# Hybrid layer: RWKV-style recurrence, causal pooling, stick-breaking attention, gated output projection

A Trainium2 kernel in Tile, and a series of changes to it. Each change is traced through the code, then its result is given.

The kernel normalises x, projects it tile by tile through w_in, runs six recurrence pairs, six attention pairs and four pooling groups, and projects the gated results through w_out. Wide products are split into high and low F32R parts and accumulated by `three`, which calls `pump` between matmuls so that generator tasks emit their own work when the model in `Pace` says their inputs are ready. Data order between the engines comes from tracked tile dependences; `Pace` only chooses the order in which instructions are emitted. PSUM is shared by tags "pj", "g" and "c" with 2, 3 and 3 banks. The SBUF pools take 9.75 KiB per partition in cp, 64 in hp, 24 in wp, 32 in yp, 25.03 in rp, 20 in ap and 28.94 in tp, 203.7 KiB in all, where the Trainium skill (SBUF — State Buffer) gives about 208 usable.

## The inputs

The reference program's inputs, by name, type and shape:

~~~text
x: float32 [1, 512, 2048]
norm_g: float32 [1, 2048]
w_in: float32 [1, 2048, 7296]
mu_a: float32 [1, 3200]
w_up: float32 [1, 64, 768]
w0: float32 [1, 768]
a_up: float32 [1, 64, 768]
a0: float32 [1, 768]
k_k: float32 [1, 768]
k_a: float32 [1, 768]
r_k: float32 [1, 12, 64]
gn_g: float32 [1, 768]
gn_b: float32 [1, 768]
pool_w: float32 [1, 4, 128, 128]
pool_scale: float32 [1, 512]
qn_g: float32 [1, 64]
kn_g: float32 [1, 64]
w_out: float32 [1, 2048, 2048]
~~~

## The kernel

This version passes the check below.

~~~python
import math
from contextlib import ExitStack
import concourse.bass as bass
import concourse.tile as tile
from concourse import mybir
from concourse._compat import with_exitstack
F32 = mybir.dt.float32
F32R = mybir.dt.float32r
AF = mybir.ActivationFunctionType
ALU = mybir.AluOpType
P = 128
D = 2048
T = 512
HD = 64
C = 64
NC_ = T // C
KT = D // P
NPAIR = 6
NPOOL = 4
WINDOWS = (2, 4, 8, 16)
RMS_EPS = 1e-6
GN_EPS = 64e-5
V_G = 0
V_MU = 16
V_W0 = 41
V_A0 = 47
V_KK = 53
V_KA = 59
V_RK = 65
V_GNG = 71
V_GNB = 77
V_PS = 83
V_QN = 87
V_KN = 88
NV = 89
K_ID = 0
K_ONE = 128
K_STRICT = 256
K_INCL = 320
K_ICNT = 384
K_UNIT = 448
NK = 449
NFIRST = 3
BANKS = {"pj": 2, "g": 3, "c": 3}
MARGIN = 1.5
TIGHT = 0.05
AHEAD = 300
EVACUATE = 25
DL = 4.0
def tile_order():
    tiles = [("wdad", 0)]
    for p in range(NPAIR):
        tiles += [("k", p), ("r", p), ("v", p), ("ga", p)]
        tiles += [("cq", p), ("ck", p), ("cv", p), ("cg", p)]
    for g in range(NPOOL):
        tiles += [("pu", g), ("pg", g)]
    return tiles
def tile_column(kind, i):
    rw, dec, pool = 768, 64, 512
    a_cols = 4 * rw + 2 * dec
    base = {
        "r": 0, "k": rw, "v": 2 * rw, "ga": 3 * rw, "wdad": 4 * rw,
        "pu": a_cols, "pg": a_cols + pool,
        "cq": a_cols + 2 * pool, "ck": a_cols + 2 * pool + rw,
        "cv": a_cols + 2 * pool + 2 * rw, "cg": a_cols + 2 * pool + 3 * rw,
    }[kind]
    return base + i * P
TILES = tile_order()
TILE_INDEX = {t: n for n, t in enumerate(TILES)}
MU_TILES = [t for t in TILES if t[0] in ("wdad", "k", "r", "v", "ga")]
MU_INDEX = {t: n for n, t in enumerate(MU_TILES)}
Y_TILE = {("a", i): i for i in range(6)} | {("b", i): 6 + i for i in range(4)} | {("c", i): 10 + i for i in range(6)}
class Pace:
    def __init__(self):
        self.now = 0.0
        self.ready = {}
        self.read = {}
        self.busy = {"dve": [], "act": [], "pool": []}
        self.slots = {}
        self.queue = 0.0
    @staticmethod
    def key(a):
        return a.tensor.name if hasattr(a, "tensor") else a.name
    @staticmethod
    def free(a):
        n = 1
        for e in a.shape[1:]:
            n *= e
        return n
    def place(self, eng, at, cost):
        q = self.busy[eng]
        i, t = 0, at
        for i, (b, e) in enumerate(q):
            if e <= t:
                continue
            if t + cost <= b:
                q.insert(i, (t, t + cost))
                break
            t = e
        else:
            q.append((t, t + cost))
        del q[:-80]
        return t + cost
    def cost(self, eng, f, out, ins):
        n = self.free(out)
        if eng == "act":
            return 0.2 + n * 0.00083
        if eng == "pool":
            if f in ("memset", "affine_select"):
                return 0.05 + n * 0.0011
            return 0.08 + n * (0.0028 if f == "tensor_scalar" else 0.0033)
        if f in ("tensor_scalar", "tensor_copy", "memset") and not any(self.key(a) in self.read_psum for a in ins):
            n *= 0.5
        return 0.065 + n * 0.00104
    read_psum = frozenset()
    def record(self, eng, f, out, ins):
        at = self.now
        for a in ins:
            at = max(at, self.ready.get(self.key(a), 0.0))
        end = self.place(eng, at, self.cost(eng, f, out, ins))
        self.ready[self.key(out)] = end + 0.12
        for a in ins:
            k = self.key(a)
            self.read[k] = max(self.read.get(k, 0.0), end)
    def matmul(self, out, lhsT, rhs):
        n = self.free(rhs)
        m = self.free(lhsT)
        if rhs.dtype == F32R:
            c = max(n / 2400.0, m * 0.00083)
        else:
            c = max(4 * max(n, 64) / 2400.0, 0.1) * (0.6 if m <= 64 or rhs.shape[0] <= 64 else 1.0)
        self.now += c + 0.004
        self.ready[self.key(out)] = self.now + 0.28
    def transfer(self, out, src):
        at = max(self.now, self.ready.get(self.key(src), 0.0))
        if at < self.now + 1.0:
            at = self.queue = max(at, self.queue) + 0.45
        self.ready[self.key(out)] = at + DL
    def bank(self, tag, bufs, nm):
        q = self.slots.setdefault(tag, [])
        if len(q) >= bufs:
            q.remove(min(q, key=lambda k: self.read.get(k, 1e9)))
        q.append(nm)
    def bank_at(self, tag, bufs):
        q = self.slots.get(tag, [])
        if len(q) < bufs:
            return 0.0
        return min(self.read.get(k, 1e9) for k in q)
class Timed:
    def __init__(self, engine, eng, pace):
        self.engine, self.eng, self.pace = engine, eng, pace
    def __getattr__(self, f):
        call = getattr(self.engine, f)
        if f == "preload_act_table_set":
            return call
        def issue(*args, **kw):
            aps = [a for a in list(args) + list(kw.values()) if hasattr(a, "shape")]
            out = kw["out"] if "out" in kw else args[0]
            ins = [a for a in aps if a is not out]
            if f != "memset":
                self.pace.record(self.eng, f, out, ins)
            return call(*args, **kw)
        return issue
@with_exitstack
def hybrid_trunk_kernel(ctx: ExitStack, tc: tile.TileContext, x, xT, w_in, w_out, vecs, consts, up_w, pool_w, out, tap=None):
    nc = tc.nc
    pace = Pace()
    pe = nc.tensor
    dve, act, pool = Timed(nc.vector, "dve", pace), Timed(nc.scalar, "act", pace), Timed(nc.gpsimd, "pool", pace)
    def dma(out, in_, queue=nc.sync):
        pace.transfer(out, in_)
        queue.dma_start(out=out, in_=in_)
    cp = ctx.enter_context(tc.tile_pool(name="cp", bufs=1))
    hp = ctx.enter_context(tc.tile_pool(name="hp", bufs=1))
    wp = ctx.enter_context(tc.tile_pool(name="wp", bufs=2))
    yp = ctx.enter_context(tc.tile_pool(name="yp", bufs=1))
    rp = ctx.enter_context(tc.tile_pool(name="rp", bufs=1))
    ap = ctx.enter_context(tc.tile_pool(name="ap", bufs=1))
    tp = ctx.enter_context(tc.tile_pool(name="tp", bufs=14))
    dr = ctx.enter_context(tc.tile_pool(name="dr", bufs=2, space=bass.MemoryType.DRAM))
    ps = ctx.enter_context(tc.tile_pool(name="ps", bufs=1, space=bass.MemoryType.PSUM))
    uid = [0]
    def name(s):
        uid[0] += 1
        return f"{s}_{uid[0]}"
    TW = T + 16
    def tmpr(s="tr"):
        return tp.tile([P, TW], F32R, tag="t", name=name(s))[:, 0:T]
    def tmp(s="t", cols=T):
        return tp.tile([P, TW], F32, tag="t", name=name(s))[:, 0:cols]
    def bank(tag, s):
        t = ps.tile([P, 512], F32, tag=tag, bufs=BANKS[tag], name=name(s))
        pace.bank(tag, BANKS[tag], Pace.key(t))
        return t
    def pj():
        return bank("pj", "pj")
    def gb(s="g"):
        return bank("g", s)
    def cb(s="c"):
        return bank("c", s)
    vec = cp.tile([P, NV], F32, name="vec")
    dma(out=vec, in_=vecs)
    kon = cp.tile([P, NK], F32, name="kon")
    ident = kon[:, K_ID:K_ID + P]
    bone = kon[:, K_ONE:K_ONE + P]
    strict = kon[:, K_STRICT:K_STRICT + C]
    incl = kon[:, K_INCL:K_INCL + C]
    unit = kon[:, K_UNIT:K_UNIT + 1]
    ones_c = cp.tile([P, P], F32, name="ones_c")
    dve.memset(ones_c, 1.0 / D)
    bone_r = cp.tile([P, P], F32R, name="bone_r")
    bmean_r = cp.tile([P, P], F32R, name="bmean_r")
    biases = cp.tile([P, 4], F32, name="biases")
    for i, b in enumerate((RMS_EPS, GN_EPS, -0.5, 0.0)):
        dve.memset(biases[:, i:i + 1], b)
    eps_rms, eps_gn, neg_half = biases[:, 0:1], biases[:, 1:2], biases[:, 2:3]
    nvec = cp.tile([P, 14], F32, name="nvec")
    def load_constants():
        dma(out=kon, in_=consts)
        dve.tensor_copy(out=bone_r, in_=bone)
        dve.tensor_scalar(bmean_r, bone, 1.0 / HD, None, ALU.mult)
        dve.tensor_scalar(nvec[:, 0:12], vec[:, V_W0:V_W0 + 12], -1.0, None, ALU.mult)
        dve.tensor_scalar(nvec[:, 12:13], vec[:, V_QN:V_QN + 1], HD ** -0.5, None, ALU.mult)
    hh = [hp.tile([P, T], F32R, tag=f"hh{k}", name=f"hh{k}") for k in range(KT)]
    hl = [hp.tile([P, T], F32R, tag=f"hl{k}", name=f"hl{k}") for k in range(KT)]
    rstd = cp.tile([P, T], F32, name="rstd")
    ssum = [None]
    warm = ps.tile([P, 512], F32, tag="pj", bufs=BANKS["pj"], name="warm")
    for _ in range(11):
        pe.matmul(warm[:, 0:P], ones_c, ones_c, start=True, stop=True)
    xk = []
    raw0 = {}
    KQ = 4
    for pl, tag, parts in ((ap, "q2", 1), (ap, "k2", 1), (ap, "w3", 1), (rp, "bk", 2), (rp, "bkt", 2), (rp, "rx", 2),
                           (rp, "uv", 2), (rp, "amr", 3), (ap, "wt", 2)):
        xt = pl.tile([P, parts, T], F32, tag=tag, name=name("x"))
        k = len(xk)
        dma(out=xt, in_=xT[k:k + parts].rearrange("k p t -> p k t"))
        xk += [xt[:, i, :] for i in range(parts)]
        for n in range(NFIRST if len(xk) > 2 else 1):
            j = n if len(xk) > 2 else len(xk) - 1
            kq = 0 if len(xk) < 4 else (len(xk) - 1) // KQ
            if (kq, j) not in raw0:
                raw0[kq, j] = tmp("fr")
                dma(out=raw0[kq, j], in_=w_in[j, :, kq * KQ * P:(kq + 1) * KQ * P])
    def load_h(k):
        g = vec[:, V_G + k:V_G + k + 1]
        act.activation(hh[k], xk[k], AF.Copy, scale=g)
        dve.scalar_tensor_tensor(hl[k], xk[k], g, hh[k].bitcast(F32), ALU.mult, ALU.subtract)
        if ssum[0] is None:
            ssum[0] = tmp("ssum")
            act.activation(ssum[0], xk[k], AF.Square)
        else:
            sq = tmp("sq")
            act.activation(sq, xk[k], AF.Square)
            pool.tensor_tensor(ssum[0], ssum[0], sq, ALU.add)
    def newton_rsqrt(ms, eps, bias, t=None):
        y0 = tmp("y0")
        act.activation(y0, ms, AF.Ln, bias=bias)
        act.activation(y0, y0, AF.Exp, scale=-0.5)
        t = tmp("nt") if t is None else t
        dve.tensor_tensor(t, y0, y0, ALU.mult)
        dve.scalar_tensor_tensor(t, ms, eps, t, ALU.add, ALU.mult)
        dve.tensor_scalar(t, t, -0.5, 1.5, ALU.mult, ALU.add)
        return y0, t
    def emit_rstd():
        ms = gb("ms")
        pe.matmul(ms, ones_c, ssum[0], start=True, stop=True)
        y0, t = newton_rsqrt(ms, RMS_EPS, eps_rms)
        dve.tensor_tensor(rstd, y0, t, ALU.mult)
    tasks = []
    def mm(o, lhsT, rhs, start=True, stop=True):
        pe.matmul(o, lhsT, rhs, start=start, stop=stop)
        pace.matmul(o, lhsT, rhs)
    def transpose(o, src):
        pe.transpose(o, src, ident)
        pace.now += 0.11
        pace.ready[Pace.key(o)] = pace.now + 0.28
    def need(*tiles, tag=None, margin=MARGIN):
        def at():
            t = max([pace.ready.get(Pace.key(a), 0.0) for a in tiles] + [0.0])
            return margin + (max(t, pace.bank_at(tag, BANKS[tag])) if tag else t)
        return at
    def soon(*tiles):
        return need(*tiles, margin=-1.5)
    def spawn(gen):
        tasks.append([gen, lambda: 0.0])
    def pump(force=False):
        for t in list(tasks):
            while t in tasks and (force or t[1]() <= pace.now):
                try:
                    t[1] = next(t[0])
                except StopIteration:
                    tasks.remove(t)
                    break
                if t[1] is None:
                    t[1] = lambda: 0.0
                    break
    got = {}
    def split(src):
        h = tmpr("sh")[:, 0:src.shape[-1]]
        l = tmpr("sl")[:, 0:src.shape[-1]]
        act.copy(out=h, in_=src)
        dve.tensor_tensor(l, src, h.bitcast(F32), ALU.subtract)
        return h, l
    def block_sum(o, blocks, parts):
        mm(o, blocks, parts[0], True, False)
        mm(o, blocks, parts[1], False, True)
    HK = KT // 2
    def split_weights(src):
        raw = wp.tile([P, HK * P], F32, tag="raw", bufs=2, name=name("raw"))
        dma(out=raw, in_=src)
        wh = wp.tile([P, HK * P], F32R, tag="wh", name=name("wh"))
        wl = wp.tile([P, HK * P], F32R, tag="wl", name=name("wl"))
        act.copy(out=wh, in_=raw)
        dve.tensor_tensor(wl, raw, wh.bitcast(F32), ALU.subtract)
        return wh, wl
    def three(out_ps, ah, al, bh, bl, first, last):
        mm(out_ps, ah, bh, first, False)
        pump()
        mm(out_ps, ah, bl, False, False)
        pump()
        mm(out_ps, al, bh, False, last)
        pump()
    stream = []
    for n in range(NFIRST, len(TILES)):
        for half in range(2):
            stream.append(w_in[n, :, half * HK * P:(half + 1) * HK * P])
    first_out = len(stream)
    for n in range(4):
        for kk in range(KT // 2):
            stream.append(w_out[n, kk])
    fetched = {}
    def fetch(i):
        if i < len(stream) and i not in fetched:
            with tc.high_priority(offset=AHEAD if i > 1 else 60):
                fetched[i] = split_weights(stream[i])
    def weights(i):
        fetch(i)
        fetch(i + 1)
        return fetched.pop(i)
    def project(n):
        o = pj()
        for half in range(2):
            wh, wl = weights(2 * (n - NFIRST) + half)
            for j in range(HK):
                k = half * HK + j
                sl = slice(j * P, (j + 1) * P)
                three(o, wh[:, sl], wl[:, sl], hh[k], hl[k], k == 0, k == KT - 1)
        return o
    def scaled(o):
        u = tmp("u")
        with tc.high_priority(offset=EVACUATE):
            dve.tensor_tensor(u, o, rstd, ALU.mult)
        return u
    def shifted(o, n, dst=None):
        mu = vec[:, V_MU + MU_INDEX[TILES[n]]:V_MU + MU_INDEX[TILES[n]] + 1]
        u = tmp("u", T + 1)
        pool.memset(u[:, 0:1], 0.0)
        with tc.high_priority(offset=EVACUATE):
            dve.tensor_tensor(u[:, 1:], o, rstd, ALU.mult)
        d = tmp("d")
        pool.tensor_tensor(d, u[:, :T], u[:, 1:], ALU.subtract)
        s = dst if dst is not None else d
        dve.scalar_tensor_tensor(s, d, mu, u[:, 1:], ALU.mult, ALU.add)
        return s
    def sigmoid(src, bias=None, post=None):
        e = tmp("e")
        if bias is None:
            act.activation(e, src, AF.Exp, scale=-1.0)
        else:
            act.activation(e, src, AF.Exp, scale=-1.0, bias=bias)
        pool.tensor_scalar(e, e, 1e18, None, ALU.min)
        act.activation(e, e, AF.Ln, bias=1.0)
        if post is None:
            act.activation(e, e, AF.Exp, scale=-1.0)
        else:
            act.activation(e, e, AF.Exp, scale=-1.0, bias=post)
        return e
    yt = {}
    def ytile(branch, i):
        n = Y_TILE[(branch, i)]
        yt[n] = yp.tile([P, T], F32, tag=f"y{n}", name=f"y{n}")
        return yt[n]
    def scratch(slot, s):
        return yp.tile([P, T], F32, tag=f"y{6 + slot}", name=name(s))
    def silu_into(dst, src):
        s = sigmoid(src)
        pool.tensor_tensor(dst, src, s, ALU.mult)
    wd2 = cp.tile([P, T], F32R, name="wd2")
    ad2 = cp.tile([P, T], F32R, name="ad2")
    lo, hi = slice(0, HD), slice(HD, P)
    quad = ((0, lo, hi), (1, hi, lo))
    B = 32
    def rwkv(p):
        col = lambda v: vec[:, v + p:v + p + 1]
        while ("k", p) not in got or (p > 0 and not done.get(("mid", p - 1))):
            yield None
        ks = got.pop(("k", p))
        up = tmp("up", 2 * P)
        dma(out=up, in_=up_w[p])
        uph, upl = split(up)
        sq = tmp("sq")
        act.activation(sq, ks, AF.Square, scale=col(V_KK))
        sqp = split(sq)
        yield need(uph, upl, wd2, tag="g")
        dec = gb("dec")
        mm(dec, uph[:, 0:P], wd2, True, False)
        mm(dec, upl[lo, 0:P], wd2[lo, :], False, True)
        lam = sigmoid(dec, bias=nvec[:, p:p + 1], post=neg_half)
        yield need(ad2, tag="g")
        av = gb("av")
        mm(av, uph[:, P:2 * P], ad2, True, False)
        mm(av, upl[hi, P:2 * P], ad2[hi, :], False, True)
        a = sigmoid(av, bias=nvec[:, 6 + p:7 + p])
        yield need(*sqp, tag="g")
        ss = gb("ss")
        block_sum(ss, bone_r, sqp)
        rn = sq
        dve.tensor_scalar(rn, ss, 1e-24, None, ALU.max)
        act.activation(rn, rn, AF.Ln)
        act.activation(rn, rn, AF.Exp, scale=-0.5)
        c = tmp("c")
        for j in range(NC_):
            cj = slice(j * C, (j + 1) * C)
            dve.tensor_tensor_scan(c[:, cj], unit.to_broadcast([P, C]), lam[:, cj], 0.0, ALU.mult, ALU.add)
        e = tmp("E", NC_ * (C + 1)).rearrange("p (c t) -> p c t", c=NC_)
        pool.memset(e[:, :, 0:1], 1.0)
        c3 = c.rearrange("p (c t) -> p c t", t=C)
        act.activation(e[:, :, 1:], c3, AF.Exp, scale=-1.0)
        ei = lam
        act.activation(ei, c, AF.Exp)
        ei3 = ei.rearrange("p (c t) -> p c t", t=C)
        ec = rp.tile([P, NC_], F32, tag="ec", name=name("ec"))
        pool.tensor_copy(out=ec, in_=e[:, :, C])
        yield soon(rn)
        kkn = rn
        dve.scalar_tensor_tensor(kkn, ks, col(V_KK), rn, ALU.mult, ALU.mult)
        kk3 = kkn.rearrange("p (c t) -> p c t", t=C)
        ba = c
        dve.tensor_tensor(ba, kkn, a, ALU.mult)
        ba3 = ba.rearrange("p (c t) -> p c t", t=C)
        kp = a
        dve.tensor_scalar(a, a, 1.0, col(V_KA), ALU.subtract, ALU.mult)
        dve.scalar_tensor_tensor(kp, a, 1.0, ks, ALU.add, ALU.mult)
        kp3 = kp.rearrange("p (c t) -> p c t", t=C)
        while p > 0 and not done.get(("rwkv", p - 1)):
            yield None
        bk = rp.tile([P, NC_, 2, C], F32, tag="bk", name=name("bk"))
        amr = rp.tile([P, NC_, 3, C], F32, tag="amr", name=name("amr"))
        for h, s in ((0, lo), (1, hi)):
            dve.scalar_tensor_tensor(bk[s, :, h, :], ba3[s], -1.0, ei3[s], ALU.mult, ALU.mult)
            dve.tensor_tensor(bk[s, :, 1 - h, :], kp3[s], ei3[s], ALU.mult)
            dve.tensor_tensor(amr[s, :, h, :], kk3[s], e[s, :, 0:C], ALU.mult)
        while ("r", p) not in got:
            yield None
        rs = got.pop(("r", p))
        r3 = rs.rearrange("p (c t) -> p c t", t=C)
        dve.tensor_tensor(amr[:, :, 2, :], r3, e[:, :, 1:], ALU.mult)
        m1 = tmp("m1")
        dve.scalar_tensor_tensor(m1, rs, col(V_RK), kp, ALU.mult, ALU.mult)
        yield soon(rs)
        bkt = rp.tile([P, NC_, P], F32, tag="bkt", name=name("bkt"))
        rx = rp.tile([P, NC_, 2, C], F32, tag="rx", name=name("rx"))
        lt = rp.tile([P, NC_, C], F32, tag="lt", name=name("lt"))
        ms = strict.rearrange("p (o t) -> p o t", o=1)
        mi = incl.rearrange("p (o t) -> p o t", o=1)
        for half in range(2):
            cs = slice(4 * half, 4 * half + 4)
            for h, s, other in quad:
                yield need(*([amr, bk] if half == 0 and h == 0 else []), tag="g")
                g = gb("gm")
                for j in range(4):
                    cc = 4 * half + j
                    rhs = amr[s, cc, 0:3:2, :] if h == 0 else amr[s, cc, 1:3, :]
                    mm(g[:, j * P:(j + 1) * P], bk[s, cc, :, :], rhs)
                g4 = g.rearrange("p (c a t) -> p c a t", c=4, a=2)
                dve.tensor_tensor(lt[s, cs, :], g4[s, :, 0, :], ms[s].to_broadcast([HD, 4, C]), ALU.mult)
                dve.tensor_tensor(amr[other, cs, h, :], g4[other, :, 0, :], ms[other].to_broadcast([HD, 4, C]), ALU.mult)
                dve.tensor_tensor(rx[:, cs, h, :], g4[:, :, 1, :], mi.to_broadcast([P, 4, C]), ALU.mult)
        s1 = dr.tile([32, B, B], F32, tag="s1", name=name("s1"))
        s2 = dr.tile([32, B, B], F32, tag="s2", name=name("s2"))
        s1v = s1.rearrange("(c h b) s t -> s c h b t", h=2, b=2)
        s2v = s2.rearrange("(c h b) s t -> s c h b t", h=2, b=2)
        for h in range(2):
            for b in range(2):
                r0 = h * HD + b * B
                dma(out=s1v[:, :, h, b, :], in_=lt[r0:r0 + B, :, b * B:(b + 1) * B])
        for half in range(2):
            yield need(bk, tag="g")
            tr = gb("tr")
            for j in range(4):
                transpose(tr[:, j * P:(j + 1) * P], bk[:, 4 * half + j, :, :])
            act.copy(out=bkt[:, 4 * half:4 * half + 4, :], in_=tr.rearrange("p (c t) -> p c t", c=4))
        nblk = rp.tile([P, B, B], F32, tag="bk", name=name("nblk"))
        xblk = tmp("xblk", 8 * B).rearrange("p (i t) -> p i t", t=B)
        s1r = s1.rearrange("k (i g) t -> g k i t", g=4)
        s2r = s2.rearrange("k (i g) t -> g k i t", g=4)
        for r in range(4):
            dma(out=nblk[r * B:(r + 1) * B], in_=s1)
        dma(out=xblk, in_=s1r)
        yield soon(xblk)
        pr = tmp("pr")
        for j in range(1, B - 1):
            m = B - 1 - j
            ni = (j + 3) // 4
            prv = pr[:, :ni * m].rearrange("p (s t) -> p s t", t=m)
            dve.tensor_tensor(prv, xblk[:, 0:ni, j:j + 1].to_broadcast([P, ni, m]),
                              nblk[:, j:j + 1, j + 1:B].to_broadcast([P, ni, m]), ALU.mult)
            dve.tensor_tensor(xblk[:, 0:ni, j + 1:B], xblk[:, 0:ni, j + 1:B], prv, ALU.add)
            if j % 6 == 0:
                yield soon(xblk)
        for r in range(4):
            dve.memset(xblk.rearrange("p i t -> p (i t)")[r * B:(r + 1) * B, r:8 * B:B + 4], 1.0)
        dma(out=s2r, in_=xblk)
        for h in range(2):
            for b in range(2):
                r0 = h * HD + b * B
                dma(out=lt[r0:r0 + B, :, b * B:(b + 1) * B], in_=s2v[:, :, h, b, :])
        while ("v", p) not in got:
            yield None
        vs = got.pop(("v", p))
        m1p = split(m1)
        yield need(*m1p, tag="g")
        bn = gb("bn")
        block_sum(bn, bone_r, m1p)
        bv = scratch(0, "bv")
        dve.tensor_tensor(bv, bn, vs, ALU.mult)
        uv = rp.tile([P, NC_, 2, C], F32, tag="uv", name=name("uv"))
        yield need(vs, tag="g")
        vt = gb("vt")
        for j in range(4):
            transpose(vt[:, j * P:(j + 1) * P], vs[:, j * P:(j + 1) * P])
        vt4 = vt.rearrange("p (c h v) -> p c h v", c=4, h=2)
        for h, dst in ((0, hi), (1, lo)):
            for par, src in ((0, lo), (1, hi)):
                dve.tensor_copy(out=uv[dst, par::2, h, :], in_=vt4[src, :, h, :])
        yield soon(lt)
        xt = tmp("xt")
        dve.transpose(xt, lt.rearrange("p c t -> p (c t)"))
        xt3 = xt.rearrange("p (c t) -> p c t", t=C)
        yield need(xt, tag="g")
        q1 = gb("q1")
        w1 = tmp("w1", NC_ * B)
        for cc in range(NC_):
            for h in range(2):
                r0 = h * HD
                mm(q1[r0 + B:r0 + 2 * B, cc * B:(cc + 1) * B], lt[r0:r0 + B, cc, B:C], xt3[r0:r0 + B, cc, 0:B])
        for h in range(2):
            r0 = h * HD + B
            dve.tensor_copy(out=w1[r0:r0 + B, :], in_=q1[r0:r0 + B, :NC_ * B])
        yield need(w1, tag="g")
        q2 = gb("q2")
        for cc in range(NC_):
            for h in range(2):
                r0 = h * HD
                mm(q2[r0:r0 + B, cc * B:(cc + 1) * B], w1[r0 + B:r0 + C, cc * B:(cc + 1) * B], lt[r0 + B:r0 + C, cc, B:C])
        for h in range(2):
            r0 = h * HD
            dve.tensor_copy(out=lt[r0:r0 + B, :, B:C], in_=q2[r0:r0 + B, :NC_ * B].rearrange("p (c t) -> p c t", t=B))
        done[("mid", p)] = True
        y = scratch(1, "yc")
        for h, s, o in quad:
            pool.memset(uv[s, 0, h, :], 0.0)
        for cc in range(NC_):
            last = cc + 1 == NC_
            yield need(amr, uv, tag="c", margin=TIGHT)
            wps = cb("w")
            for h, s, o in quad:
                mm(wps[s, 0:C], amr[:, cc, h, :], uv[:, cc, h, :])
            wsb = rp.tile([P, C], F32, tag="wsb", bufs=2, name=name("wsb"))
            dve.tensor_copy(out=wsb, in_=wps[:, 0:C])
            if not last:
                se = rp.tile([P, C], F32, tag="se", bufs=2, name=name("se"))
                for h, s, o in quad:
                    dve.tensor_scalar(se[s, :], uv[s, cc, h, :], ec[s, cc:cc + 1], None, ALU.mult)
            yield need(wsb, lt, tag="c", margin=TIGHT)
            yps = cb("y")
            for h, s, o in quad:
                mm(yps[s, 0:C], uv[s, cc, h, :], amr[s, cc, 2, :], True, False)
            ups = cb("u")
            for h, s, o in quad:
                mm(ups[s, 0:C], lt[s, cc, :], wsb[s, :])
            for h, s, o in quad:
                dve.tensor_copy(out=uv[s, cc, h, :], in_=ups[s, 0:C])
            yield need(uv, tag=None if last else "c", margin=TIGHT + 0.1)
            if not last:
                sps = cb("s")
                for h, s, o in quad:
                    mm(sps[s, 0:C], bkt[:, cc, h * HD:(h + 1) * HD], uv[:, cc, h, :])
                for h, s, o in quad:
                    dve.scalar_tensor_tensor(uv[s, cc + 1, h, :], sps[s, 0:C], ec[s, cc:cc + 1], se[s, :], ALU.mult, ALU.add)
            for h, s, o in quad:
                mm(yps[s, 0:C], uv[:, cc, h, :], rx[:, cc, h, :], False, True)
            act.copy(out=y[:, cc * C:(cc + 1) * C], in_=yps[:, 0:C])
        done[("rwkv", p)] = True
        yp2 = split(y)
        yield need(*yp2, tag="g")
        mu = gb("mu")
        block_sum(mu, bmean_r, yp2)
        dve.tensor_tensor(y, y, mu, ALU.subtract)
        sq = tmp("sq")
        act.activation(sq, y, AF.Square)
        sqp = split(sq)
        yield need(*sqp, tag="g")
        var = gb("var")
        block_sum(var, bmean_r, sqp)
        act.activation(sq, var, AF.Ln, bias=eps_gn)
        act.activation(sq, sq, AF.Exp, scale=-0.5)
        dve.scalar_tensor_tensor(y, y, col(V_GNG), sq, ALU.mult, ALU.mult)
        dve.scalar_tensor_tensor(y, y, col(V_GNB), bv, ALU.add, ALU.add)
        gate = yt[Y_TILE[("a", p)]]
        dve.tensor_tensor(gate, y, gate, ALU.mult)
        done[("gn", p)] = True
    def attention(p):
        qk = []
        for kind, gain, slot in (("cq", nvec[:, 12:13], 2), ("ck", vec[:, V_KN:V_KN + 1], 3)):
            while (kind, p) not in got:
                yield None
            raw = got.pop((kind, p))
            dst = scratch(slot, kind)
            sq = tmp("qs")
            act.activation(sq, raw, AF.Square)
            sqp = split(sq)
            yield need(*sqp, tag="g")
            ms = gb("qm")
            block_sum(ms, bmean_r, sqp)
            y0, t = newton_rsqrt(ms, RMS_EPS, eps_rms, sq)
            dve.scalar_tensor_tensor(raw, raw, gain, y0, ALU.mult, ALU.mult)
            dve.tensor_tensor(dst, raw, t, ALU.mult)
            qk.append(dst)
        q, k = qk
        yield need(q, k)
        kr = tmpr("kr")
        act.copy(out=kr, in_=k)
        klo = tmpr("klo")
        dve.tensor_tensor(klo, k, kr.bitcast(F32), ALU.subtract)
        head = []
        for h in range(2):
            s = slice(h * HD, (h + 1) * HD)
            other = hi if h == 0 else lo
            q2 = ap.tile([P, T], F32R, tag="q2", name=name("q2"))
            k2 = ap.tile([P, T], F32R, tag="k2", name=name("k2"))
            act.copy(out=q2[s, :], in_=q[s, :])
            dve.tensor_tensor(q2[other, :], q[s, :], q2[s, :].bitcast(F32), ALU.subtract)
            dve.tensor_copy(out=k2[s, :], in_=kr[s, :])
            act.copy(out=k2[other, :], in_=k[s, :])
            blocks = {}
            for segs, width in ((((3, 0),), 512), (((2, 0), (0, 384)), 512), (((1, 0),), 256)):
                yield need(q2, k2, klo, tag="g")
                z = gb("z")
                for i, off in segs:
                    mm(z[:, off:off + (i + 1) * P], q2[:, i * P:(i + 1) * P], k2[:, 0:(i + 1) * P], True, False)
                    mm(z[:, off:off + (i + 1) * P], q2[s, i * P:(i + 1) * P], klo[s, 0:(i + 1) * P], False, True)
                zz = z[:, 0:width]
                n = ap.tile([P, 512], F32, tag="n", bufs=2, name=name("n"))
                n = n[:, 0:width]
                act.activation(n, zz, AF.Abs)
                act.activation(n, n, AF.Exp, scale=-1.0)
                act.activation(n, n, AF.Ln, bias=1.0)
                dve.scalar_tensor_tensor(n, zz, 0.0, n, ALU.max, ALU.add)
                d0 = segs[0][0] * P
                nd = len(segs)
                pat = [[0, nd], [-1, P]] if nd > 1 else [[-1, P]]
                diag = lambda t: t[:, d0:d0 + nd * P].rearrange("p (a t) -> p a t", a=nd) if nd > 1 else t[:, d0:d0 + P]
                pool.affine_select(out=diag(n), in_=diag(n), pattern=pat, compare_op=ALU.is_gt, fill=0.0, base=0, channel_multiplier=1)
                w = ap.tile([P, width], F32, tag=f"w{segs[0][0]}", name=name("w"))
                for i, off in segs:
                    sg = slice(off, off + (i + 1) * P)
                    dve.tensor_tensor_scan(w[:, sg][:, ::-1], unit.to_broadcast([P, (i + 1) * P]), n[:, sg][:, ::-1], 0.0, ALU.mult, ALU.add)
                dve.tensor_tensor(w, zz, w, ALU.subtract)
                pool.affine_select(out=diag(w), in_=diag(w), pattern=pat, compare_op=ALU.is_gt, fill=-1e5, base=0, channel_multiplier=1)
                act.activation(w, w, AF.Exp)
                for i, off in segs:
                    for j in range(i + 1):
                        blocks[(i, j)] = w[:, off + j * P:off + (j + 1) * P]
            head.append(blocks)
            if h == 0:
                while ("cv", p) not in got:
                    yield None
                vs = got.pop(("cv", p))
                yield need(vs, tag="g", margin=MARGIN + 2.0)
                vt = ap.tile([P, 4, P], F32, tag="vt", name=name("vt"))
                vps = gb("vps")
                for j in range(4):
                    transpose(vps[:, j * P:(j + 1) * P], vs[:, j * P:(j + 1) * P])
                act.copy(out=vt, in_=vps.rearrange("p (j c) -> p j c", j=4))
            wt = ap.tile([P, 1280], F32, tag="wt", name=name("wt"))
            pos = {}
            off = 0
            for js, width in (((0,), 512), ((1, 3), 512), ((2,), 256)):
                yield need(*blocks.values(), tag="g", margin=MARGIN + 2.0)
                tps = gb("wT")
                o2 = 0
                for j in js:
                    pos[j] = off + o2
                    for i in range(j, 4):
                        transpose(tps[:, o2:o2 + P], blocks[(i, j)])
                        o2 += P
                dst = wt[:, off:off + width]
                (dve.tensor_copy if js[0] != 1 else act.copy)(out=dst, in_=tps[:, 0:width])
                off += width
            yield need(wt, vt, tag="g")
            o = gb("o")
            for j in range(4):
                mm(o[s, j * P:T], vt[:, j, s], wt[:, pos[j]:pos[j] + T - j * P], j == 0, j == 3)
            while ("cg", p) not in got:
                yield None
            y = yt[Y_TILE[("c", p)]]
            dve.tensor_tensor(y[s, :], o[s, :], y[s, :], ALU.mult)
        done[("att", p)] = True
    def pooling(g):
        while ("pu", g) not in got:
            yield None
        u = got.pop(("pu", g))
        win = WINDOWS[g]
        pw = tmp("pw", P)
        dma(out=pw, in_=pool_w[g])
        cur = u
        span = 1
        while span < win:
            nxt = tmp("psum", 16 + T)
            pool.memset(nxt[:, 0:16], 0.0)
            dve.tensor_tensor(nxt[:, 16:], cur[:, 16:], cur[:, 16 - span:16 + T - span], ALU.add)
            cur = nxt
            span *= 2
        d = tmp("pd")
        dve.scalar_tensor_tensor(d, cur[:, 16:], 1.0 / win, u[:, 16:], ALU.mult, ALU.subtract)
        edge = tp.tile([P, 16], F32, tag="edge", bufs=1, name=name("edge"))
        dve.tensor_tensor(edge[:, 0:win], cur[:, 16:16 + win], kon[:, K_ICNT + g * 16:K_ICNT + g * 16 + win], ALU.mult)
        dve.tensor_tensor(d[:, 0:win], edge[:, 0:win], u[:, 16:16 + win], ALU.subtract)
        while ("pg", g) not in got or not done.get(("gn", NPAIR - 1)) or not done.get(("att", NPAIR - 1)):
            yield None
        yield need(d, pw, tag="g")
        o = gb("po")
        mm(o, pw, d)
        y = ytile("b", g)
        dve.scalar_tensor_tensor(y, o, vec[:, V_PS + g:V_PS + g + 1], got.pop(("pg", g)), ALU.mult, ALU.mult)
        done[("pool", g)] = True
    done = {}
    act.preload_act_table_set("natural_log_exp_and_others")
    def finish(n, o):
        kind, i = TILES[n]
        if kind == "wdad":
            wa = shifted(o, n)
            th = act.activation(wa[lo, :], wa[lo, :], AF.Tanh)
            with tc.issue_after(th.ins):
                act.preload_act_table_set("natural_log_exp_and_others")
            act.copy(out=wd2[lo, :], in_=wa[lo, :])
            dve.tensor_tensor(wd2[hi, :], wa[lo, :], wd2[lo, :].bitcast(F32), ALU.subtract)
            act.copy(out=ad2[hi, :], in_=wa[hi, :])
            dve.tensor_tensor(ad2[lo, :], wa[hi, :], ad2[hi, :].bitcast(F32), ALU.subtract)
        elif kind in ("k", "r", "v"):
            got[(kind, i)] = shifted(o, n)
        elif kind == "ga":
            silu_into(ytile("a", i), shifted(o, n))
        elif kind in ("cq", "ck", "cv"):
            got[(kind, i)] = scaled(o)
        elif kind == "cg":
            silu_into(ytile("c", i), scaled(o))
            got[(kind, i)] = True
        elif kind == "pu":
            u = tmp("pu", 16 + T)
            pool.memset(u[:, 0:16], 0.0)
            dve.tensor_tensor(u[:, 16:], o, rstd, ALU.mult)
            got[(kind, i)] = u
        else:
            u = scaled(o)
            silu_into(u, u)
            got[(kind, i)] = u
    first = [cb("first") for _ in range(NFIRST)]
    for kq in range(KT // KQ):
        parts = []
        for j in range(KQ):
            load_h(kq * KQ + j)
            if j < NFIRST:
                raw = raw0[kq, j]
                fh, fl = (yp.tile([P, T], F32R, tag=f"y{6 * (kq % 2) + 2 * j + i}", name=name("first")) for i in range(2))
                act.copy(out=fh, in_=raw)
                dve.tensor_tensor(fl, raw, fh.bitcast(F32), ALU.subtract)
                parts.append((fh, fl))
        for j in range(KQ):
            k = kq * KQ + j
            for n in range(NFIRST):
                sl = slice(j * P, (j + 1) * P)
                three(first[n], parts[n][0][:, sl], parts[n][1][:, sl], hh[k], hl[k], k == 0, k == KT - 1)
    load_constants()
    def begin():
        yield need(ssum[0], tag="g")
        emit_rstd()
        for n in range(NFIRST):
            finish(n, first[n])
    spawn(begin())
    for p in range(NPAIR):
        spawn(rwkv(p))
        spawn(attention(p))
    for g in range(NPOOL):
        spawn(pooling(g))
    for n in range(NFIRST, len(TILES)):
        finish(n, project(n))
    order = list(range(6)) + list(range(10, 16)) + list(range(6, 10))
    while len(tasks) > 1:
        pump(True)
    yh, yl = {}, {}
    def split_y(i):
        k = order[i]
        while 6 <= k < 10 and tasks:
            pump(True)
        yh[k] = hp.tile([P, T], F32R, tag=f"hh{i}", name=f"yh{k}")
        yl[k] = hp.tile([P, T], F32R, tag=f"hl{i}", name=f"yl{k}")
        act.copy(out=yh[k], in_=yt[k])
        dve.tensor_tensor(yl[k], yt[k], yh[k].bitcast(F32), ALU.subtract)
    tags = ("c",) * 3 + ("g",) * 3 + ("pj",) * 2
    used = 0
    for nb in range(4):
        accs = []
        for tb in range(4):
            accs.append(bank(tags[used % 8], "oacc"))
            used += 1
        for i2 in range(KT // 2):
            if nb == 0:
                split_y(2 * i2)
                split_y(2 * i2 + 1)
            wh, wl = weights(first_out + nb * (KT // 2) + i2)
            for tb in range(4):
                ts_ = slice(tb * P, (tb + 1) * P)
                for i in (2 * i2, 2 * i2 + 1):
                    k = order[i]
                    sl = slice((i % 2) * 512, (i % 2) * 512 + 512)
                    three(accs[tb], yh[k][:, ts_], yl[k][:, ts_], wh[:, sl], wl[:, sl], i == 0, i == KT - 1)
        for tb in range(4):
            xr = tmp("xr")
            dma(out=xr, in_=x[tb * P:(tb + 1) * P, nb * 512:(nb + 1) * 512])
            dve.tensor_tensor(xr, accs[tb], xr, ALU.add)
            dma(out=out[tb * P:(tb + 1) * P, nb * 512:(nb + 1) * 512], in_=xr)
    if tap is not None:
        for i in range(KT):
            dma(out=tap[i], in_=yt[i])
def _pack(inputs):
    import numpy as np
    f = {n: np.asarray(a) for n, a in inputs.items()}
    x = np.ascontiguousarray(f["x"][0])
    xT = np.ascontiguousarray(x.T).reshape(KT, P, T)
    w = f["w_in"][0]
    w_in = np.empty((len(TILES), P, KT, P), w.dtype)
    for n, (kind, i) in enumerate(TILES):
        c0 = tile_column(kind, i)
        w_in[n] = w[:, c0:c0 + P].reshape(KT, P, P).transpose(1, 0, 2)
    w_in = w_in.reshape(len(TILES), P, KT * P)
    order = list(range(6)) + list(range(10, 16)) + list(range(6, 10))
    wo = f["w_out"][0].reshape(KT, P, 4, 512)[order]
    w_out = np.ascontiguousarray(wo.reshape(KT // 2, 2, P, 4, 512).transpose(3, 0, 2, 1, 4)).reshape(4, KT // 2, P, 1024)
    vecs = np.zeros((P, NV), x.dtype)
    def put(at, v):
        v = np.asarray(v).reshape(-1, P)
        vecs[:, at:at + v.shape[0]] = v.T
    put(V_G, f["norm_g"][0])
    for n, (kind, i) in enumerate(MU_TILES):
        c0 = tile_column(kind, i)
        put(V_MU + n, f["mu_a"][0][c0:c0 + P])
    put(V_W0, f["w0"][0])
    put(V_A0, f["a0"][0])
    put(V_KK, f["k_k"][0])
    put(V_KA, f["k_a"][0])
    put(V_RK, f["r_k"][0])
    put(V_GNG, f["gn_g"][0])
    put(V_GNB, f["gn_b"][0])
    put(V_PS, f["pool_scale"][0])
    put(V_QN, np.tile(f["qn_g"][0], 2))
    put(V_KN, np.tile(f["kn_g"][0], 2))
    consts = np.zeros((P, NK), np.float32)
    i = np.arange(P)
    consts[:, K_ID:K_ID + P] = np.eye(P)
    consts[:, K_ONE:K_ONE + P] = (i[:, None] // HD) == (i[None, :] // HD)
    t = np.arange(C)
    consts[:, K_STRICT:K_STRICT + C] = (i[:, None] % C) < t[None, :]
    consts[:, K_INCL:K_INCL + C] = (i[:, None] % C) <= t[None, :]
    for g, win in enumerate(WINDOWS):
        consts[:, K_ICNT + 16 * g:K_ICNT + 16 * g + 16] = 1.0 / np.minimum(np.arange(1, 17), win)
    consts[:, K_UNIT] = 1.0
    ups = np.stack([np.tile(f[n][0], (2, 1)).reshape(P, NPAIR, P) for n in ("w_up", "a_up")], axis=2)
    up_w = ups.transpose(1, 0, 2, 3).reshape(NPAIR, P, 2 * P)
    return {
        "x": x, "xT": xT, "w_in": w_in, "w_out": w_out, "vecs": vecs, "consts": consts,
        "up_w": np.ascontiguousarray(up_w), "pool_w": np.ascontiguousarray(f["pool_w"][0]),
    }
def kernel(**inputs):
    import numpy as np
    import concourse.bacc as bacc
    from concourse.bass_utils import run_bass_kernel_spmd
    arrays = _pack(inputs)
    nc = bacc.Bacc("TRN2", target_bir_lowering=False, num_devices=1)
    args = {}
    for n, a in arrays.items():
        args[n] = nc.dram_tensor(f"in_{n}", a.shape, mybir.dt.from_np(a.dtype), kind="ExternalInput").ap()
    out = nc.dram_tensor("out_0", (T, D), F32, kind="ExternalOutput").ap()
    with tile.TileContext(nc) as tc:
        hybrid_trunk_kernel(tc, *args.values(), out)
    r = run_bass_kernel_spmd(nc, [{f"in_{n}": a for n, a in arrays.items()}], core_ids=[0])
    return np.asarray(r.results[0]["out_0"]).reshape(1, T, D)
~~~

## The check

Each version is built for the chip and then run in the instruction-level simulator with its race detector on. The run must end, and the outputs must be finite and agree with the reference within bounds. A version can fail by a data race (a PSUM bank conflict among them), a semaphore race, a deadlock, NaN or inf, wrong values, a read of memory that it has not written, or a refusal by the build. The simulator fills memory that was never written with NaN and refuses most reads of bytes that still belong to an earlier tile. Tile gives a tile its slot at its first write; tiles of one tag take their slots in the order in which the code first writes them, while other ready work may be reordered; a deadlock over slots is found when the kernel is built.

## Change 1, to the kernel above

~~~diff
--- before.py
+++ after.py
@@ -231,8 +231,8 @@
     xk = []
     raw0 = {}
     KQ = 4
-    for pl, tag, parts in ((ap, "q2", 1), (ap, "k2", 1), (ap, "w3", 1), (rp, "bk", 2), (rp, "bkt", 2), (rp, "rx", 2),
-                           (rp, "uv", 2), (rp, "amr", 3), (ap, "wt", 2)):
+    for pl, tag, parts in ((ap, "q2", 1), (ap, "k2", 1), (ap, "w30", 1), (rp, "bk", 2), (rp, "bkt", 2), (rp, "rx", 2),
+                           (rp, "uv", 2), (rp, "amr", 3), (ap, "w20", 1), (ap, "w21", 1)):
         xt = pl.tile([P, parts, T], F32, tag=tag, name=name("x"))
         k = len(xk)
         dma(out=xt, in_=xT[k:k + parts].rearrange("k p t -> p k t"))
@@ -406,12 +406,12 @@
         yield need(uph, upl, wd2, tag="g")
         dec = gb("dec")
         mm(dec, uph[:, 0:P], wd2, True, False)
-        mm(dec, upl[lo, 0:P], wd2[lo, :], False, True)
+        mm(dec, upl[:, 0:P], wd2, False, True)
         lam = sigmoid(dec, bias=nvec[:, p:p + 1], post=neg_half)
         yield need(ad2, tag="g")
         av = gb("av")
         mm(av, uph[:, P:2 * P], ad2, True, False)
-        mm(av, upl[hi, P:2 * P], ad2[hi, :], False, True)
+        mm(av, upl[:, P:2 * P], ad2, False, True)
         a = sigmoid(av, bias=nvec[:, 6 + p:7 + p])
         yield need(*sqp, tag="g")
         ss = gb("ss")
@@ -645,9 +645,12 @@
             dve.tensor_tensor(q2[other, :], q[s, :], q2[s, :].bitcast(F32), ALU.subtract)
             dve.tensor_copy(out=k2[s, :], in_=kr[s, :])
             act.copy(out=k2[other, :], in_=k[s, :])
+            kl2 = ap.tile([P, T], F32R, tag="kl2", name=name("kl2"))
+            pool.tensor_copy(out=kl2[s, :], in_=klo[s, :])
+            pool.tensor_copy(out=kl2[other, :], in_=klo[s, :])
             blocks = {}
             for segs, width in ((((3, 0),), 512), (((2, 0), (0, 384)), 512), (((1, 0),), 256)):
-                yield need(q2, k2, klo, tag="g")
+                yield need(q2, k2, kl2, tag="g")
                 z = gb("z")
                 for i, off in segs:
                     mm(z[:, off:off + (i + 1) * P], q2[:, i * P:(i + 1) * P], k2[:, 0:(i + 1) * P], True, False)
@@ -664,7 +667,7 @@
                 pat = [[0, nd], [-1, P]] if nd > 1 else [[-1, P]]
                 diag = lambda t: t[:, d0:d0 + nd * P].rearrange("p (a t) -> p a t", a=nd) if nd > 1 else t[:, d0:d0 + P]
                 pool.affine_select(out=diag(n), in_=diag(n), pattern=pat, compare_op=ALU.is_gt, fill=0.0, base=0, channel_multiplier=1)
-                w = ap.tile([P, width], F32, tag=f"w{segs[0][0]}", name=name("w"))
+                w = ap.tile([P, width], F32, tag=f"w{segs[0][0]}{h}", name=name("w"))
                 for i, off in segs:
                     sg = slice(off, off + (i + 1) * P)
                     dve.tensor_tensor_scan(w[:, sg][:, ::-1], unit.to_broadcast([P, (i + 1) * P]), n[:, sg][:, ::-1], 0.0, ALU.mult, ALU.add)
@@ -685,29 +688,32 @@
                 for j in range(4):
                     transpose(vps[:, j * P:(j + 1) * P], vs[:, j * P:(j + 1) * P])
                 act.copy(out=vt, in_=vps.rearrange("p (j c) -> p j c", j=4))
-            wt = ap.tile([P, 1280], F32, tag="wt", name=name("wt"))
-            pos = {}
-            off = 0
-            for js, width in (((0,), 512), ((1, 3), 512), ((2,), 256)):
-                yield need(*blocks.values(), tag="g", margin=MARGIN + 2.0)
+        o = None
+        for js, width in (((0,), 512), ((1, 3), 512), ((2,), 256)):
+            parts = []
+            for h in range(2):
+                yield need(*head[h].values(), tag="g", margin=MARGIN + 2.0)
                 tps = gb("wT")
-                o2 = 0
+                pos = {}
+                off = 0
                 for j in js:
-                    pos[j] = off + o2
+                    pos[j] = slice(off, off + T - j * P)
                     for i in range(j, 4):
-                        transpose(tps[:, o2:o2 + P], blocks[(i, j)])
-                        o2 += P
-                dst = wt[:, off:off + width]
-                (dve.tensor_copy if js[0] != 1 else act.copy)(out=dst, in_=tps[:, 0:width])
-                off += width
-            yield need(wt, vt, tag="g")
-            o = gb("o")
-            for j in range(4):
-                mm(o[s, j * P:T], vt[:, j, s], wt[:, pos[j]:pos[j] + T - j * P], j == 0, j == 3)
-            while ("cg", p) not in got:
-                yield None
-            y = yt[Y_TILE[("c", p)]]
-            dve.tensor_tensor(y[s, :], o[s, :], y[s, :], ALU.mult)
+                        transpose(tps[:, off:off + P], head[h][(i, j)])
+                        off += P
+                wt = tmp("wt", width)
+                (dve.tensor_copy if h == 0 else act.copy)(out=wt, in_=tps[:, 0:width])
+                parts.append(wt)
+            yield need(*parts, vt, tag="g" if o is None else None)
+            if o is None:
+                o = gb("o")
+            for j in js:
+                for h, s in ((0, lo), (1, hi)):
+                    mm(o[s, j * P:T], vt[:, j, s], parts[h][:, pos[j]], j == 0, j == 2)
+        while ("cg", p) not in got:
+            yield None
+        y = yt[Y_TILE[("c", p)]]
+        dve.tensor_tensor(y, o, y, ALU.mult)
         done[("att", p)] = True
     def pooling(g):
         while ("pu", g) not in got:
~~~

The change stages x in per-head w tiles, runs the low decay matmuls over all partitions, copies klo into kl2, and accumulates both heads' outputs in one bank o. Two things are to be checked: whether each partition half of o stays one group from j == 0 to j == 2 across its yields, and whether tags "g" and "t" always have a slot that can free while o and parts are held.

`o` is allocated once, and the rounds issue j = 0, 1, 3, 2 for each half. `j == 0` starts over columns 0:512 and `j == 2` comes last. Half `lo` is partitions 0-63 and `hi` 64-127. The Trainium skill (PSUM — Partial Sum Buffer) states that a starting matmul clears written bits only in its bank on the 32-partition quadrants it writes. The start for `hi` therefore leaves `lo` accumulating, and `y` reads `o` only after the loop.

Within a task every other "g" tile is filled and read between two yields, so a pair's `o` holds one bank of three and the others turn over; even the `o` of two pairs at once would leave one. `parts` holds two "t" tiles, freed by their round's matmuls; the last reads of `kr` and `klo` are emitted by then, so attention swaps two tiles for two.

Both heads' w tiles stay live under separate tags, 10 KiB instead of 5; kl2 adds 2 and the dropped "wt" returns 5, giving 205.7 of 208 KiB. `up_w` repeats in both halves, so the full low matmuls add only the genuine low-by-low product.

Verdict: it passes the check.

Result: the version passed the check.

## Change 2, on top of change 1

~~~diff
--- before.py
+++ after.py
@@ -654,7 +654,7 @@
                 z = gb("z")
                 for i, off in segs:
                     mm(z[:, off:off + (i + 1) * P], q2[:, i * P:(i + 1) * P], k2[:, 0:(i + 1) * P], True, False)
-                    mm(z[:, off:off + (i + 1) * P], q2[s, i * P:(i + 1) * P], klo[s, 0:(i + 1) * P], False, True)
+                    mm(z[:, off:off + (i + 1) * P], q2[:, i * P:(i + 1) * P], kl2[:, 0:(i + 1) * P], False, True)
                 zz = z[:, 0:width]
                 n = ap.tile([P, 512], F32, tag="n", bufs=2, name=name("n"))
                 n = n[:, 0:width]
~~~

The change makes the second score matmul of each segment contract all of q2 with kl2, where it took half s of q2 and klo. Two things are to be checked: whether both partition halves of kl2 hold the current head's klo before z is accumulated, and whether the added product of q2[other, :] with kl2 belongs in the score.

Inside `for h in range(2)`, two `pool.tensor_copy` lines fill `kl2[s, :]` and `kl2[other, :]` from `klo[s, :]`, 64 partitions each, 128 together. `klo` is finished before the loop, and the matmul's tracked read of `kl2` orders it after both copies. Tag "kl2" has one slot: head 1's copies wait for head 0's four `kl2` matmuls, which are emitted earlier and need nothing from head 1, so no circle forms.

`q2[s, :]` holds the rounded q and `q2[other, :]` the remainder q − rounded q. Both halves of `k2` hold the rounded k. The first matmul therefore gives q times rounded k. The second used to add rounded q times the remainder of k; over all partitions it also adds remainder times remainder. The two together hold all four products of the split q and k, and the added product is the one that was missing from the full score.

Output columns and the `True, False` and `False, True` flags are unchanged. `Pace.matmul` costs F32R by free sizes only, so the emission order is that of the version it starts from.

Verdict: it passes the check.

Result: the version passed the check.

## Change 3, to the kernel above

~~~diff
--- before.py
+++ after.py
@@ -406,7 +406,7 @@
         yield need(uph, upl, wd2, tag="g")
         dec = gb("dec")
         mm(dec, uph[:, 0:P], wd2, True, False)
-        mm(dec, upl[lo, 0:P], wd2[lo, :], False, True)
+        mm(dec, upl[:, 0:P], wd2, False, True)
         lam = sigmoid(dec, bias=nvec[:, p:p + 1], post=neg_half)
         yield need(ad2, tag="g")
         av = gb("av")
@@ -664,7 +664,7 @@
                 pat = [[0, nd], [-1, P]] if nd > 1 else [[-1, P]]
                 diag = lambda t: t[:, d0:d0 + nd * P].rearrange("p (a t) -> p a t", a=nd) if nd > 1 else t[:, d0:d0 + P]
                 pool.affine_select(out=diag(n), in_=diag(n), pattern=pat, compare_op=ALU.is_gt, fill=0.0, base=0, channel_multiplier=1)
-                w = ap.tile([P, width], F32, tag=f"w{segs[0][0]}", name=name("w"))
+                w = ap.tile([P, width], F32, tag=f"w{segs[0][0]}{h}", name=name("w"))
                 for i, off in segs:
                     sg = slice(off, off + (i + 1) * P)
                     dve.tensor_tensor_scan(w[:, sg][:, ::-1], unit.to_broadcast([P, (i + 1) * P]), n[:, sg][:, ::-1], 0.0, ALU.mult, ALU.add)
~~~

The change runs the low matmul of dec over all partitions of upl and wd2, and gives attention's w tiles a separate tag per head. Two things are to be checked: whether the six per-head w tags fit in SBUF beside wt and the w3 tile used for x, and whether upl's two halves match what wd2[lo, :] and wd2[hi, :] hold.

`tag=f"w{segs[0][0]}{h}"` produces w30, w31, w20, w21, w10 and w11. Their widths 512, 512 and 256 give 2, 2 and 1 KiB per head, 10 KiB in all. The x list still names `(ap, "w3", 1)`, a seventh tag that no attention tile shares any more, at 2 KiB. Together that is 12 KiB where w3, w2 and w1 took 5, and `wt` keeps its 5 KiB, so ap grows from 20 to 27 KiB.

The pools opened before tp now sum to 9.75 + 64 + 24 + 32 + 25.03 + 27 = 181.8 KiB. Of the usable 208, 26.2 KiB remain. tp needs 14 slots of 528 × 4 bytes and 64 bytes for `edge`, 28.94 KiB, so it cannot be placed.

The matmul is sound: `up_w` tiles the 64 rows of `w_up` twice, so both halves of `upl` hold the same low part, against the high part in `wd2[lo, :]` and the remainder in `wd2[hi, :]`. It adds a genuine product term. The build is refused for space in tp.

Verdict: the build refuses it.

Result: the version was refused by the build.

~~~text
ValueError: Not enough space for pool "tp" with 28.9375 kb per partition, max_allocated=0 in MemoryType.SB. There was 26.0625 kb per partition left
  Pool allocated at kernel.py:179
  line 898, in kernel: hybrid_trunk_kernel(tc, *args.values(), out)
~~~

## Change 4, to the kernel above

~~~diff
--- before.py
+++ after.py
@@ -41,7 +41,7 @@
 K_UNIT = 448
 NK = 449
 NFIRST = 3
-BANKS = {"pj": 2, "g": 3, "c": 3}
+BANKS = {"pj": 2, "g": 3, "c": 2, "y": 1}
 MARGIN = 1.5
 TIGHT = 0.05
 AHEAD = 300
@@ -128,7 +128,7 @@
         if rhs.dtype == F32R:
             c = max(n / 2400.0, m * 0.00083)
         else:
-            c = max(4 * max(n, 64) / 2400.0, 0.1) * (0.6 if m <= 64 or rhs.shape[0] <= 64 else 1.0)
+            c = max(4 * max(n, 64) / 2400.0, 0.214 if m > 64 else 0.1) * (0.6 if m <= 64 or rhs.shape[0] <= 64 else 1.0)
         self.now += c + 0.004
         self.ready[self.key(out)] = self.now + 0.28
     def transfer(self, out, src):
~~~

The change lowers BANKS["c"] from three to two, adds a one-bank "y" entry, and raises the modelled minimum cost of wide F32 matmuls. Two things are to be checked: whether the NFIRST tiles in first, all accumulating at once from cb, have enough "c" slots, and whether the accs drawn from tags in the output projection can all be held open together under the new counts.

`first` holds three "c" tiles against two slots. `first[0]` and `first[1]` read their own parts, y0 to y3 and y6 to y9, so their matmuls reach k == 15 without `first[2]`. `begin` then reads them, a slot frees, and the third tile proceeds. In the recurrence `yps` is held beside one of `ups` or `sps`, which is two.

At nb == 0, `tags[used % 8]` gives "c", "c", "c", "g". `accs[0]` and `accs[1]` take both "c" slots, and each keeps its slot until `dve.tensor_tensor(xr, accs[tb], xr, ALU.add)`, after i == 15. `accs[2]` cannot start i2 == 0.

Each weight pair is read by all four accumulators, and tags "wh" and "wl" have two slots. Pairs 0 and 1 therefore stay held for `accs[2]`. `accs[0]` and `accs[1]` finish i2 == 1 and need pair 2, whose `wh` has no slot. So `accs[2]` waits for "c", "c" waits for pair 2, and pair 2 waits for `accs[2]`. The circle closes. The unused "y" entry and the cost model supply no slot.

Verdict: it deadlocks.

Result: the version deadlocked.

~~~text
DeadlockException: Deadlock detected!
Tile wh_1439_8251 (needed by I-8253, InstTensorCopy from kernel.py::162) is waiting for a slot of tag 'wh' of pool 'wp' (bufs=2); all of that tag's slots are held by wh_1426_8159, wh_1435_8209.
Tile oacc_1432_8197 (needed by I-8229, InstMatmult from kernel.py::273) is waiting for a slot of tag 'c' of pool 'ps' (bufs=2); all of that tag's slots are held by oacc_1430_8195, oacc_1431_8196.
Tile raw_1444_8325 (needed by I-8326, InstDMACopy from kernel.py::172) is waiting for a slot of tag 'raw' of pool 'wp' (bufs=2); all of that tag's slots are held by raw_1438_8249, raw_1441_8287.
[cut]
~~~
